# A change to a kernel

A Trainium2 kernel in raw Bass. Each change is traced through the code before it is run; then its result is given, and at the end why.

## The inputs

From the reference program:

~~~python
D_MODEL = 1024
BATCH = 1
SEQ = 1024
DEPTH = 1
DEC_BATCH = 8
DEC_SEQ = 16
PAST_LEN = 512
CHUNK = 64
N_HEADS = 8
HEAD_DIM = 64
ATTN_WIDTH = N_HEADS * HEAD_DIM
LRU_WIDTH = D_MODEL - ATTN_WIDTH
LRU_BLOCKS = 8
LRU_BLOCK_DIM = LRU_WIDTH // LRU_BLOCKS
CONV_W = 4
RGLRU_C = 8.0
D_FF = 4 * D_MODEL
Q_BLOCK = 128
EPS = 1e-6
ATTN_SCALE = 1.0 / math.sqrt(HEAD_DIM)
SPLITS = (ATTN_WIDTH, 2 * ATTN_WIDTH, 3 * ATTN_WIDTH, 3 * ATTN_WIDTH + N_HEADS,
          3 * ATTN_WIDTH + N_HEADS + LRU_WIDTH)
IN_WIDTH = 3 * ATTN_WIDTH + N_HEADS + 2 * LRU_WIDTH
kernel_name = "hymba_fox_rglru_streaming_step"
_drawn_inputs = setup_inputs
def setup_inputs(seed: int = 0) -> dict:
    key = jax.random.key(seed)
    ks = jax.random.split(key, 32)
    f32 = jnp.float32
    nrm = lambda k, shape, s: jax.random.normal(k, shape, f32) * s
    u = jax.random.uniform(ks[14], (DEPTH, LRU_WIDTH), f32, 0.9, 0.999)
    return {
        "x_prompt": nrm(ks[0], (BATCH, SEQ, D_MODEL), 1.0),
        "x_sample": nrm(ks[1], (DEC_BATCH, DEC_SEQ, D_MODEL), 1.0),
        "cache_k": nrm(ks[2], (DEPTH, DEC_BATCH, PAST_LEN, N_HEADS, HEAD_DIM), 1.0),
        "cache_v": nrm(ks[3], (DEPTH, DEC_BATCH, PAST_LEN, N_HEADS, HEAD_DIM), 1.0),
        "cache_logf": jax.nn.log_sigmoid(3.0 + nrm(ks[4], (DEPTH, DEC_BATCH, PAST_LEN, N_HEADS), 1.0)),
        "state_h": nrm(ks[5], (DEPTH, DEC_BATCH, LRU_WIDTH), 0.5),
        "state_conv": nrm(ks[6], (DEPTH, DEC_BATCH, CONV_W - 1, LRU_WIDTH), 1.0),
        "ln1": 1.0 + nrm(ks[7], (DEPTH, D_MODEL), 0.02),
        "w_in": nrm(ks[8], (DEPTH, D_MODEL, IN_WIDTH), D_MODEL ** -0.5),
        "b_f": 3.0 + nrm(ks[9], (DEPTH, N_HEADS), 0.5),
        "q_gain": 1.0 + nrm(ks[10], (DEPTH, HEAD_DIM), 0.02),
        "k_gain": 1.0 + nrm(ks[11], (DEPTH, HEAD_DIM), 0.02),
        "conv_w": nrm(ks[12], (DEPTH, CONV_W, LRU_WIDTH), CONV_W ** -0.5),
        "conv_b": nrm(ks[13], (DEPTH, LRU_WIDTH), 0.02),
        "w_gate_a": nrm(ks[15], (DEPTH, LRU_BLOCKS, LRU_BLOCK_DIM, LRU_BLOCK_DIM), LRU_BLOCK_DIM ** -0.5),
        "b_gate_a": nrm(ks[16], (DEPTH, LRU_WIDTH), 0.1),
        "w_gate_x": nrm(ks[17], (DEPTH, LRU_BLOCKS, LRU_BLOCK_DIM, LRU_BLOCK_DIM), LRU_BLOCK_DIM ** -0.5),
        "b_gate_x": nrm(ks[18], (DEPTH, LRU_WIDTH), 0.1),
        "lru_lambda": jnp.log(u) - jnp.log1p(-u),
        "g_attn_out": 1.0 + nrm(ks[19], (DEPTH, ATTN_WIDTH), 0.02),
        "g_lru_out": 1.0 + nrm(ks[20], (DEPTH, LRU_WIDTH), 0.02),
        "w_out": nrm(ks[21], (DEPTH, D_MODEL, D_MODEL), D_MODEL ** -0.5),
        "ln2": 1.0 + nrm(ks[22], (DEPTH, D_MODEL), 0.02),
        "w_up": nrm(ks[23], (DEPTH, D_MODEL, D_FF), D_MODEL ** -0.5),
        "w_down": nrm(ks[24], (DEPTH, D_FF, D_MODEL), D_FF ** -0.5),
    }
def setup_inputs(seed=0):
    import zlib
    import numpy as np
    out = dict(_drawn_inputs(seed))
    spreads = {}
    factors = {'q_gain': 5.587, 'k_gain': 2.759, 'g_attn_out': 5.538, 'g_lru_out': 5.747, 'ln2': 3.722}
    for name, (base, spread) in spreads.items():
        noise = np.random.default_rng([zlib.crc32(name.encode()), seed]).standard_normal(out[name].shape)
        drawn = base * np.exp(spread * noise) if base else spread * noise
        out[name] = __import__('jax').numpy.asarray(drawn.astype(out[name].dtype))
    for name, factor in factors.items():
        out[name] = (out[name] * factor).astype(out[name].dtype)
    return out
~~~

## The kernel

This version passes the check below. Parts that the changes do not touch are left out, as marked.

~~~python
from contextlib import ExitStack
import numpy as np
import concourse.bass as bass
from concourse import mybir
F32 = mybir.dt.float32
F32R = mybir.dt.float32r
BF16 = mybir.dt.bfloat16
ALU = mybir.AluOpType
ACT = mybir.ActivationFunctionType
AX_X = mybir.AxisListType.X
P = 128
D = 1024
SEQ = 1024
DEC_B = 8
DEC_T = 16
PAST = 512
H = 8
# ... lines 18 to 23 left out
T_ALL = SEQ + DEC_B * DEC_T
NT = T_ALL // P
KC = D // P
# ... lines 27 to 32 left out
XR_COL = F_COL + H
YG_COL = XR_COL + LW
# ... lines 35 to 39 left out
KP = PAST // P
KEYS = PAST + P
# ... lines 42 to 44 left out
SPAN = 4 * P
# ... lines 46 to 49 left out
def streaming_step(nc, x_prompt, x_sample, cache_k, cache_v, cache_logf, state_h, state_conv, ln1, w_in, b_f,
# ... lines 51 to 53 left out
                   k_sample, v_sample, logf_sample, h_sample, conv_sample):
    ctx = ExitStack()
    def sem(name):
        return ctx.enter_context(nc.semaphore(name))
    def sb(scope, name, shape, dt=F32):
        return scope.enter_context(nc.sbuf_tensor(name, shape, dt))
    h_hi = sb(ctx, "h_hi", [P, KC, T_ALL], F32R)
    h_lo = sb(ctx, "h_lo", [P, KC, T_ALL], F32R)
    under = ExitStack()
    x_in = sb(under, "x_in", [P, 3, D])
    ln1_b = sb(under, "ln1_b", [P, D])
    rows = sb(under, "rows", [ROWS, LW])
    over = ExitStack()
    x_more = sb(over, "x_more", [P, 3, D])
    x_pad = sb(over, "x_pad", [P, 128])
    cc = sb(over, "cc", [64, KEYS])
    c_mid = sb(over, "c_mid", [64, KEYS], BF16)
    over.close()
    k_c = sb(over, "k_c", [P, 2, KP, P])
    v_c = sb(over, "v_c", [P, 4, KP, P])
    over.close()
    keys_first = sb(over, "keys_first", [P, 2, KP, P])
    pt = sb(over, "pt", [P, 6, SPAN])
    o_own = sb(over, "o_own", [P, 2, P])
    over.close()
    cp = sb(over, "cp", [H, SEQ])
    c_row = sb(over, "c_row", [40, SEQ], F32R)
    f_rows = sb(over, "f_rows", [2 * H, T_ALL])
    over.close()
    under.close()
    mix = sb(ctx, "mix", [P, KC, T_ALL])
    ident = sb(ctx, "ident", [P, P])
    ones_col = sb(ctx, "ones_col", [P, 1])
# ... lines 87 to 98 left out
    c_past = sb(front, "c_past", [P, 2, KEYS], BF16)
# ... lines 100 to 113 left out
    probs = sb(cross, "probs", [P, 2, KEYS])
    pts = sb(cross, "pts", [P, KEYS])
# ... lines 116 to 123 left out
    ones_w = sb(cross, "ones_w", [64, 512])
    cc_new = sb(cross, "cc_new", [64, DEC_T])
    c_new = sb(cross, "c_new", [64, DEC_T])
# ... lines 127 to 144 left out
    q_blocks = sb(pair, "q_blocks", [P, DEC_B, 2, DEC_T])
# ... lines 146 to 162 left out
    spad = sb(lru, "spad", [P, DEC_B, 3 + DEC_T])
# ... lines 164 to 194 left out
    psum = ctx.enter_context(nc.psum_tensor("psum", [P, 8, 512], F32))
    c_dram = nc.dram_tensor("c_scratch", [H, 2, SEQ], F32).ap()
# ... lines 197 to 201 left out
    past_summed = sem("past_summed")
# ... lines 203 to 222 left out
    c_turned = sem("c_turned")
    c_own_ready = sem("c_own_ready")
    c_scanned = sem("c_scanned")
    c_split = sem("c_split")
    c_saved = sem("c_saved")
    c_past_ready = sem("c_past_ready")
    operands_set = sem("operands_set")
# ... lines 230 to 270 left out
    dve_step = sem("dve_step")
# ... lines 272 to 314 left out
    def head_rows(hp):
        return slice(hp * DH, (hp + 1) * DH)
    SHIFT_ROWS = (slice(96, 100), slice(32, 36))
    DECAY_ROWS = (slice(64, 66), slice(0, 2))
    def turned_banks(t):
        if t == NT - 1:
            return 0, 1, slice(0, P)
        return (2, 3, slice(t * P, (t + 1) * P)) if t < 4 else (0, 1, slice((t - 4) * P, (t - 3) * P))
# ... lines 323 to 333 left out
    EARLY = 3
# ... lines 335 to 381 left out
    class Steps:
        def __init__(self, eng, s):
            self.eng, self.s, self.n, self.base = eng, s, 0, 0
        def did(self, ins):
            ins.then_inc(self.s, 1)
            self.n += 1
        def link(self, ins):
            self.did(ins)
            self.eng.wait_ge(self.s, self.base + self.n)
# ... lines 391 to 395 left out
    with nc.allow_non_contiguous_dma(reason="narrow columns of small arrays"), nc.Block() as block:
        @block.sync
        def _(sp):
# ... lines 399 to 450 left out
            def lru_weights(c, u):
                at = (XR_COL, YG_COL)[u] + c * P
                sp.dma_start(raw[:, u, :].rearrange("p (k n) -> p k n", k=KC),
                             w_in_k[:, :, at:at + P]).then_inc(raw_in[u], 16)
# ... lines 455 to 468 left out
            def decay_rows(p):
                for hp in range(2):
                    sp.dma_start(KA[DECAY_ROWS[hp], hp, :].bitcast(F32), c_dram[2 * p + hp]).then_inc(c_rows_in, 16)
            def duplicates(p, g):
                n = slice(g * SPAN, (g + 1) * SPAN)
# ... lines 474 to 487 left out
            def quotients(p):
                sp.wait_ge(den_inverted, p + 1)
                sp.dma_start(share_dram[p].rearrange("a (b n) -> (a b) n", n=16), den_cols[:, 0, :]).then_inc(shares_saved, 16)
                sp.wait_ge(shares_saved, 16 * p + 16)
                if p >= 1:
                    sp.wait_ge(mix_shared, p)
                for hp in range(2):
                    sp.dma_start(shares[head_rows(hp), :].rearrange("p (a n) -> p a n", a=2),
                                 share_dram[p, 2 * hp:2 * hp + 2, :][None].to_broadcast([DH, 2, SPAN])
                                 ).then_inc(shares_in, 16)
            def pair_transfers(p):
                last = p == PAIRS - 1
                keys_out(p, 0)
# ... lines 501 to 506 stand in the diff
                keys_out(p, 2)
                if p >= 1:
                    quotients(p - 1)
                    for b in range(2):
                        past_keys(p, b)
# ... lines 512 to 523 stand in the diff
                for t in range(5, NT):
                    keys_out(p, t)
                    if t == 6 and not last:
                        for j in range(4):
                            sp.wait_ge(w_lo, 4 * p + j + 1)
                            pair_weights(p + 1, j)
                    if t == 6 and last:
                        for u in range(2):
                            sp.wait_ge(w_lo, 4 * p + u + 1)
                            lru_weights(0, u)
                if p == 0:
                    sp.wait_ge(c_past_ready, 1)
                    for b in range(2):
                        past_keys(0, b)
# ... lines 538 to 548 left out
                if not last:
                    decay_rows(p + 1)
# ... lines 551 to 636 left out
        def _(pool):
# ... lines 638 to 641 left out
            n.link(nc.gpsimd.memset(ones_w[:], 1.0))
# ... lines 643 to 656 left out
            n.link(nc.gpsimd.memset(c_past[:], 0.0))
            x_rstd_of(1)
            n.link(nc.gpsimd.memset(block_of[:], 1.0))
            n.link(nc.gpsimd.affine_select(block_of[:], block_of[:], [[-DEC_T, DEC_B]], ALU.is_ge, 0.0, base=0,
                                           channel_multiplier=1))
            n.link(nc.gpsimd.affine_select(block_of[:], block_of[:], [[DEC_T, DEC_B]], ALU.is_ge, 0.0,
                                           base=DEC_T - 1, channel_multiplier=-1))
# ... lines 664 to 670 left out
            def one_rows(hp):
                n.link(nc.gpsimd.memset(QA[DECAY_ROWS[hp], hp, :].bitcast(F32), 1.0))
                nc.gpsimd.memset(KA[SHIFT_ROWS[hp], hp, :].bitcast(F32), 1.0).then_inc(operands_set, 1)
                pool.wait_ge(operands_set, hp + 1)
# ... lines 675 to 689 left out
            n.link(nc.gpsimd.affine_select(er, er, [[-2, PAIRS], [-8, DEC_B], [-1, 2], [0, DEC_T]], ALU.not_equal,
                                           1.0, base=0, channel_multiplier=1))
            x_rstd_of(8)
            n.link(nc.gpsimd.affine_select(er, er, [[-2, PAIRS], [-8, DEC_B], [-1, 2], [0, DEC_T]], ALU.not_equal,
                                           1.0, base=-64, channel_multiplier=1))
            n.link(nc.gpsimd.tensor_copy(e_row[:].rearrange("p a m -> p (a m)"), build[:]))
            def sample_mask(g):
                for hp, fill in enumerate((-(2.0 ** 50), 2.0 ** 50)):
                    v = build[:, hp * P:(hp + 1) * P].rearrange("p (b t) -> p b t", b=DEC_B)
                    n.link(nc.gpsimd.memset(build[:, hp * P:(hp + 1) * P], 0.0))
                    n.link(nc.gpsimd.affine_select(v, v, [[-32, DEC_B], [-1, DEC_T]], ALU.is_ge, fill,
                                                   base=P * g - DEC_T * hp, channel_multiplier=1))
                    n.link(nc.gpsimd.affine_select(v, v, [[32, DEC_B], [0, DEC_T]], ALU.is_ge, fill,
                                                   base=DEC_T * (hp + 1) - 1 - P * g, channel_multiplier=-1))
# ... lines 704 to 741 left out
            def t1(b):
                for k in range(2):
                    pool.wait_ge(raw_in[2 + k], RAW_DOWN + 16 * b + 16)
                combined(nc.gpsimd.tensor_tensor(raw[:, 2, SPAN:], raw[:, 2, SPAN:], raw[:, 2, 0:SPAN], ALU.subtract),
                         wd_combined, 4 * b + 1)
            def combine_early(b):
                a11, a12, a21, a22 = up[:, 0, :], up[:, 1, :], up[:, 2, :], up[:, 3, :]
                b11, b21, first, b22 = raw[:, 2, 0:SPAN], raw[:, 3, 0:SPAN], raw[:, 2, SPAN:], raw[:, 3, SPAN:]
# ... lines 750 to 752 left out
                combined(nc.gpsimd.tensor_tensor(b22, b22, first, ALU.subtract), wd_combined, 4 * b + 2)
                combined(nc.gpsimd.tensor_tensor(a21, a11, a21, ALU.subtract), u_combined, 8 * b + 2)
                combined(nc.gpsimd.tensor_tensor(a11, a22, a11, ALU.subtract), u_combined, 8 * b + 3)
                combined(nc.gpsimd.tensor_tensor(a12, a12, a11, ALU.subtract), u_combined, 8 * b + 4)
                combined(nc.gpsimd.tensor_tensor(b11, b22, b11, ALU.subtract), wd_combined, 4 * b + 3)
                combined(nc.gpsimd.tensor_tensor(b21, b21, b22, ALU.subtract), wd_combined, 4 * b + 4)
            def late_lo(b, n, lo, hi, src):
                pool.wait_ge(u_rounded, 9 * b + n)
                combined(nc.gpsimd.tensor_tensor(lo, src, hi.bitcast(F32), ALU.subtract), late_ready, 5 * b + n - 4)
            def combine_late(b):
# ... lines 763 to 766 left out
                combined(nc.gpsimd.tensor_tensor(a21, a11, a21, ALU.subtract), u_combined, 8 * b + 6)
                combined(nc.gpsimd.tensor_tensor(a11, a22, a11, ALU.subtract), u_combined, 8 * b + 7)
                combined(nc.gpsimd.tensor_tensor(a12, a12, a11, ALU.subtract), u_combined, 8 * b + 8)
# ... lines 770 to 772 left out
            def up_lo(b):
                pool.wait_ge(wu_rounded, 2 * b + 2)
                combined(nc.gpsimd.tensor_tensor(wu_lo[:, 1, :, :].rearrange("p k n -> p (k n)"), raw[:, 1, :],
                                                 wu_hi[:, 1, :, :].rearrange("p k n -> p (k n)").bitcast(F32),
                                                 ALU.subtract), wu1_ready, b + 1)
# ... lines 778 to 787 left out
            for i, (lo, hi, src) in enumerate((
# ... lines 789 to 792 left out
                nc.gpsimd.tensor_tensor(lo, src, hi.bitcast(F32), ALU.subtract).then_inc(late_ready, 1)
        @block.scalar
        def _(act):
# ... lines 796 to 813 left out
            def first_stage(i):
# ... lines 815 to 825 left out
                    act.wait_ge(wf_in, 16)
                    nc.scalar.copy(wf[:, :, 0, :], wf_raw[:]).then_inc(wf_split, 1)
                    square(4)
                    turn_hi(3)
                if i == 1:
                    square(5)
                    turn_hi(4)
                    square(6)
                    turn_hi(5)
                    square(7)
                    forget_rows(0)
                    turn_hi(6)
                    square(8)
# ... lines 839 to 844 stand in the diff
            def lru_hi(c, u):
                act.wait_ge(raw_in[u], RAW_LRU + 16 * c + 16)
                nc.scalar.copy(wl_hi[:, u, :, :].rearrange("p k n -> p (k n)"), raw[:, u, :]).then_inc(w_hi, 1)
            def sample_past(p, b):
                act.wait_ge(kc_turned, DEC_B * p + b + 1)
                if b >= 4:
                    act.wait_ge(s_scores, 2 * p + 1)
                nc.scalar.copy(kts[:, b % 4, :], psum[:, past_bank(b), :]).then_inc(kts_a, 1)
            def sample_exp(p, g):
                act.wait_ge(s_top, 2 * p + g + 1)
                nc.scalar.activation(probs[:, g, :], two_banks(S_SCORES)[:, 0:KEYS], ACT.Exp,
                                     bias=neg_top[:, g:g + 1], accum_out=den[:, g:g + 1]).then_inc(s_exp, 1)
            def sample_turned(p, g):
# ... lines 858 to 860 left out
                nc.scalar.copy(pts[:, 0:PAST], psum[:, weights_bank(g), :]).then_inc(s_pta, 1)
# ... lines 862 to 881 left out
            def pair_act(p):
                last = p == PAIRS - 1
                def high(t, n_tiles, hp):
                    r, n = head_rows(hp), slice(t * P, (t + n_tiles) * P)
                    qb, kb, _ = turned_banks(t)
                    at = slice((t % 4) * P, (t % 4 + n_tiles) * P)
                    act.wait_ge(qk_turned, NT * p + t + n_tiles)
                    nc.scalar.activation(QA[r, hp, n], psum[r, qb, at], ACT.Copy, scale=qgain[r, 0:1]).then_inc(hi_done, 1)
                    nc.scalar.copy(KA[r, hp, n], psum[r, kb, at]).then_inc(hi_done, 1)
# ... lines 891 to 899 left out
                for t in range(NT):
# ... lines 901 to 907 left out
                    if p == 0 and t == 4:
                        act.wait_ge(small_in, 16 * SMALL)
                        act.wait_ge(operands_set, 2)
# ... lines 911 to 930 left out
                if p == 0:
                    act.wait_ge(c_past_ready, 1)
# ... lines 933 to 1003 left out
            def tile(t):
                return slice(t * P, (t + 1) * P)
# ... lines 1006 to 1150 left out
        def _(dve):
            d = Steps(dve, dve_step)
            def tile(t):
                return slice(t * P, (t + 1) * P)
# ... lines 1155 to 1161 left out
            def turn_lo(t):
                for b in range(2):
                    dve.wait_ge(h_hi_ready, 2 * t + b + 1)
                    at = (slice(None), slice(4 * b, 4 * b + 4), tile(t))
                    nc.vector.tensor_tensor(h_lo[at], psum[:, x_bank(t) + b, :].rearrange("p (k n) -> p k n", k=4),
                                            h_hi[at].bitcast(F32), ALU.subtract).then_inc(h_lo_ready, 1)
            nc.vector.memset(q_blocks[:], 0.0)
            def pair_lo(p, j):
                dve.wait_ge(w_hi, 4 * p + j + 1)
                nc.vector.tensor_tensor(wp_lo[:, 2 * j:2 * j + 2, :].rearrange("p k n -> p (k n)"), raw[:, j, 0:2 * PW3],
                                        wp_hi[:, 2 * j:2 * j + 2, :].rearrange("p k n -> p (k n)").bitcast(F32),
                                        ALU.subtract).then_inc(w_lo, 1)
            def lru_lo(c, u):
                dve.wait_ge(w_hi, V_LRU + 2 * c + u + 1)
                nc.vector.tensor_tensor(wl_lo[:, u, :, :].rearrange("p k n -> p (k n)"), raw[:, u, :],
                                        wl_hi[:, u, :, :].rearrange("p k n -> p (k n)").bitcast(F32),
                                        ALU.subtract).then_inc(w_lo, 1)
            def first_stage(i):
                if i == 0:
                    for t in range(5):
# ... lines 1182 to 1187 left out
                        if t == 2:
# ... lines 1189 to 1191 left out
                            nc.vector.tensor_tensor(wf[:, :, 1, :], wf_raw[:], wf[:, :, 0, :].bitcast(F32),
                                                    ALU.subtract).then_inc(wf_ready, 1)
                if i == 1:
                    x_mean_of(5)
                    dve.wait_ge(small_in, 16 * SMALL)
                    nc.vector.tensor_scalar(qgain[:], qgain[:], DH ** -0.5, None, ALU.mult)
                    dve.wait_ge(rows_turned, 1)
                    nc.vector.tensor_copy(param[:, :, 0:ROWS], psum[:, 5, 0:LC * ROWS].rearrange(
                        "p (c r) -> p c r", c=LC)).then_inc(params_copied, 1)
                    turn_lo(3)
                    x_norm(5)
                if i == 2:
                    for t in (6, 7, 8):
                        x_mean_of(t)
                        turn_lo(t - 2)
                        x_norm(t)
# ... lines 1208 to 1215 stand in the diff
                nc.vector.tensor_tensor_scan(cc[:, 0:PAST], ones_w[:], psum[0:64, 2, :], 0.0, ALU.mult,
                                             ALU.add).then_inc(past_summed, 1)
            def forget_sizes():
                dve.wait_ge(f_turned, 1)
                f_in = psum[:, 0, 0:2 * NT * H].rearrange("p (t a h) -> p t a h", a=2, h=H)
                l_rows = l_in[:, 0:NT * H].rearrange("p (t h) -> p t h", h=H)
                d.link(nc.vector.tensor_tensor(l_rows, f_in[:, :, 0, :], bf_b[:, None, :].to_broadcast([P, NT, H]), ALU.add))
                d.did(nc.vector.tensor_tensor(l_rows, l_rows, f_in[:, :, 1, :], ALU.add))
                d.link(nc.vector.tensor_copy(l_in[:, NT * H:NL], param[:, :, R_LAM]))
                nc.vector.scalar_tensor_tensor(l_e[:], l_in[:], -1.0, l_in[:], ALU.mult, ALU.max).then_inc(l_abs, 1)
            def forget_values():
                dve.wait_ge(l_exp, 1)
                d.link(nc.vector.tensor_scalar(l_s[:], l_e[:], 2.0, None, ALU.add))
                d.link(nc.vector.reciprocal(l_q[:], l_s[:]))
                d.link(nc.vector.tensor_tensor(l_s[:], l_e[:], l_q[:], ALU.mult))
                d.link(nc.vector.tensor_tensor(l_q[:], l_s[:], l_s[:], ALU.mult))
                d.link(nc.vector.tensor_scalar(l_f[:], l_q[:], 1.0 / 15, None, ALU.mult))
                for odd in (13, 11, 9, 7, 5, 3):
                    d.link(nc.vector.scalar_tensor_tensor(l_f[:], l_f[:], 1.0 / odd, l_q[:], ALU.add, ALU.mult))
                d.link(nc.vector.scalar_tensor_tensor(l_e[:], l_f[:], 1.0, l_s[:], ALU.add, ALU.mult))
                d.link(nc.vector.tensor_scalar(l_in[:], l_in[:], 0.0, None, ALU.min))
                nc.vector.scalar_tensor_tensor(l_f[:], l_e[:], -2.0, l_in[:], ALU.mult, ALU.add).then_inc(logf_ready, 1)
                dve.wait_ge(logf_ready, 1)
                dve.wait_ge(operands_set, 2)
                nc.vector.tensor_tensor(lf_own[:], l_f[:, None, (NT - 1) * H:NT * H].to_broadcast([P, DEC_B, H]),
                                        block_of[:, :, None].to_broadcast([P, DEC_B, H]), ALU.mult).then_inc(c_own_ready, 1)
                nc.vector.tensor_scalar(param[:, :, R_SP4], l_f[:, NT * H:NL], -4.0, None, ALU.mult)
# ... lines 1243 to 1252 stand in the diff
                d.link(nc.vector.tensor_scalar(c_row[0:H, :], cp[:], -1.0, None, ALU.mult))
                nc.vector.scalar_tensor_tensor(c_row[32:32 + H, :], cp[:], -1.0, c_row[0:H, :].bitcast(F32),
                                               ALU.mult, ALU.subtract).then_inc(c_split, 1)
            def own_sums():
                dve.wait_ge(c_turned, 3)
# ... lines 1258 to 1276 stand in the diff
                nc.vector.reciprocal(den_cols[:, 0, :], den_cols[:, 0, :]).then_inc(den_inverted, 1)
            def share_out(p):
                dve.wait_ge(shares_in, 32 * p + 32)
                dve.wait_ge(o_copied, 2 * p + 2)
                nc.vector.tensor_tensor(mix[:, p, 0:SEQ], mix[:, p, 0:SEQ], shares[:], ALU.mult).then_inc(mix_shared, 1)
            def sample_past(p, b):
                dve.wait_ge(kc_turned, DEC_B * p + b + 1)
                if b >= 4:
                    dve.wait_ge(s_scores, 2 * p + 1)
                nc.vector.tensor_copy(kts[:, b % 4, :], psum[:, past_bank(b), :]).then_inc(kts_b, 1)
            def sample_top(p, g):
                dve.wait_ge(s_scores, 2 * p + g + 1)
                d.link(nc.vector.reduce_max(top[:, g:g + 1], two_banks(S_SCORES)[:, 0:KEYS], AX_X))
                nc.vector.tensor_scalar(neg_top[:, g:g + 1], top[:, g:g + 1], -1.0, None, ALU.mult).then_inc(s_top, 1)
            def sample_turned(p, g):
# ... lines 1292 to 1294 left out
                nc.vector.tensor_copy(pts[:, PAST:], psum[:, weights_bank(g) + 1, 0:P]).then_inc(s_ptb, 1)
# ... lines 1296 to 1312 left out
            def pair_dve(p):
# ... lines 1314 to 1331 left out
                def low_queries(t, hp):
                    r, other, g = head_rows(hp), head_rows(1 - hp), t // 4
                    dve.wait_ge(hi_done, HI_PAIR * p + (2 * hp + 2 if g == 0 else 2 * hp + 10))
                    nc.vector.scalar_tensor_tensor(cross_qk[other, g, 0, hp, :], psum[r, turned_banks(t)[0], :], qgain[r, 0:1],
                                                   QA[r, hp, g * SPAN:(g + 1) * SPAN].bitcast(F32),
                                                   ALU.mult, ALU.subtract).then_inc(lo_done, 1)
                def low_keys(t, hp):
                    r, g = head_rows(hp), t // 4
                    nc.vector.tensor_tensor(cross_qk[r, g, 1, hp, :], psum[r, turned_banks(t)[1], :],
                                            KA[r, hp, g * SPAN:(g + 1) * SPAN].bitcast(F32), ALU.subtract).then_inc(lo_done, 1)
# ... lines 1342 to 1360 left out
                def add_weights(u):
                    for hp in range(2):
# ... lines 1363 to 1367 left out
                        if kt == 1:
                            if p >= 1:
                                dve.wait_ge(mix_shared, p)
                            first = pt[:, (s - 2) % 6, :]
                        else:
                            dve.wait_ge(w_added, W_ADDS * p + added_with(s) - 2)
                            first = acc
                        nc.vector.tensor_tensor(acc, first, pt[:, s % 6, 0:a1 - a0], ALU.add).then_inc(w_added, 1)
# ... lines 1376 to 1397 left out
                for t in range(NT):
                    if p == 0 and t < 2:
                        first_stage(2 * t)
                    if p >= 1:
                        samples_meanwhile(p - 1, t)
                    if t == 5:
                        if p == 0:
                            dve.wait_ge(consts_ready, 3)
                            dve.wait_ge(stored, 16 * NT)
                        for hp in range(2):
                            low_queries(0, hp)
                            low_keys(0, hp)
                    bounds_ahead(t)
                    if t == NT - 1:
# ... lines 1412 to 1417 stand in the diff
                    norm(t)
# ... lines 1419 to 1429 stand in the diff
                        share_out(p - 1)
                low_queries(4, 1)
                low_keys(4, 1)
                bound(0, 6)
                bound(0, 7)
                bound(1, 6)
                shift(0, 1)
                bound(1, 7)
                shift(1, 1)
                denominators(0)
                add_weights(5)
                dve.wait_ge(qk_turned, NT * p + NT)
                nc.vector.tensor_copy(k_own[:], psum[:, 1, 0:P]).then_inc(lo_done, 1)
# ... lines 1443 to 1462 left out
            starts = slice(SEQ, T_ALL, DEC_T)
            def chunk(c, last):
# ... lines 1465 to 1473 left out
                d.did(nc.vector.tensor_scalar(xc[:, 0:SEQ], xpad[:, 3:], pc[:, 3:4], pc[:, R_CONVB:R_CONVB + 1],
# ... lines 1475 to 1477 left out
                for j in (2, 1, 0):
                    d.did(nc.vector.scalar_tensor_tensor(xc[:, 0:SEQ], xpad[:, j:j + SEQ], pc[:, j:j + 1], xc[:, 0:SEQ],
                                                         ALU.mult, ALU.add))
                    d.link(nc.vector.scalar_tensor_tensor(xcs, spad[:, :, j:j + DEC_T], pc[:, j:j + 1], xcs,
                                                          ALU.mult, ALU.add))
                nc.vector.tensor_copy(h_keep[:, c, 9:12], xpad[:, SEQ:SEQ + 3])
                nc.vector.tensor_copy(h_keep[:, c, 12:36].rearrange("p (b j) -> p b j", b=DEC_B),
                                      spad[:, :, DEC_T:]).then_inc(xc_ready, 1)
# ... lines 1486 to 1492 left out
                if last:
                    dve.wait_ge(early_hi, 1)
                    nc.vector.tensor_tensor(h_lo[:, 0:LC, 0:EARLY * P], mix[:, 0:LC, 0:EARLY * P],
                                            h_hi[:, 0:LC, 0:EARLY * P].bitcast(F32), ALU.subtract).then_inc(early_lo, 1)
# ... lines 1497 to 1508 left out
                d.did(nc.vector.tensor_tensor(ti[:, starts], ti[:, starts], ah[:], ALU.add))
# ... lines 1510 to 1513 left out
                nc.vector.tensor_copy(h_keep[:, c, 1:9], xc[:, SEQ + DEC_T - 1:T_ALL:DEC_T])
# ... lines 1515 to 1518 left out
            def out_lo(j):
# ... lines 1520 to 1524 left out
                nc.vector.scalar_tensor_tensor(wo_lo(j), raw[:, wo_raw(j)[0], :], param[:, j % LC, r:r + 1],
                                               wo_hi(j).bitcast(F32), ALU.mult, ALU.subtract).then_inc(wo_ready, 1)
# ... lines 1527 to 1540 left out
            def mix_lo_of(t):
                dve.wait_ge(mix_hi, t + 1)
                at = slice(LC if t < EARLY else 0, KC)
                nc.vector.tensor_tensor(h_lo[:, at, tile(t)], mix[:, at, tile(t)], h_hi[:, at, tile(t)].bitcast(F32),
                                        ALU.subtract).then_inc(mix_lo, 1)
# ... lines 1546 to 1552 left out
            for t in range(NT):
# ... lines 1554 to 1556 left out
                elif t == NT - 1:
                    for c in range(2):
                        dve.wait_ge(wu_rounded, c + 1)
                        nc.vector.tensor_tensor(wu_lo[:, c, :, :].rearrange("p k n -> p (k n)"), raw[:, c, :],
                                                wu_hi[:, c, :, :].rearrange("p k n -> p (k n)").bitcast(F32),
                                                ALU.subtract).then_inc((wu_ready, wu1_ready)[c], 1)
                dve.wait_ge(xe_in[t % 2], 16 * (t // 2) + 16)
                dve.wait_ge(mix_rs, t + 1)
                for half in range(2):
                    dve.wait_ge(out_done, 2 * t + half + 1)
                    at = mix[:, 4 * half:4 * half + 4, tile(t)]
                    if half == 0:
                        dve.wait_ge(mix_lo, t + 1)
                    d.link(nc.vector.scalar_tensor_tensor(
                        at, psum[:, out_banks(t, half)[0], :].rearrange("p (k n) -> p k n", n=P), rs2[:, t % 2, 0:1],
                        x_e[:, t % 2, 4 * half:4 * half + 4, :], ALU.mult, ALU.add))
                    last = nc.vector.scalar_tensor_tensor(
                        at, psum[:, out_banks(t, half)[1], :].rearrange("p (k n) -> p k n", n=P), rs2[:, t % 2, 1:2], at,
# ... lines 1575 to 1582 left out
                for u in ([t - 1] if t else []) + ([t] if t == NT - 1 else []):
                    if u == t:
                        h2_of(dve, t)
                    for b in range(2):
                        dve.wait_ge(h2_hi, 2 * u + b + 1)
                        at = (slice(None), slice(4 * b, 4 * b + 4), tile(u))
                        nc.vector.tensor_tensor(h_lo[at], psum[:, H2 + b, :].rearrange("p (k n) -> p k n", k=4),
                                                h_hi[at].bitcast(F32), ALU.subtract).then_inc(h2_lo, 1)
# ... lines 1591 to 1593 left out
            def up_lo(b):
                dve.wait_ge(wu_rounded, 2 * b + 1)
                nc.vector.tensor_tensor(wu_lo[:, 0, :, :].rearrange("p k n -> p (k n)"), raw[:, 0, :],
                                        wu_hi[:, 0, :, :].rearrange("p k n -> p (k n)").bitcast(F32),
                                        ALU.subtract).then_inc(wu_ready, 1)
            def down_lo(b, slot, src, n):
                dve.wait_ge(wd_rounded, 7 * b + n)
                nc.vector.tensor_tensor(wd_lo[:, slot, :], src, wd_hi[:, slot, :].bitcast(F32),
                                        ALU.subtract).then_inc(wd_ready, 1)
            def u_lo(b, n, lo, hi, src):
                dve.wait_ge(u_rounded, 9 * b + n)
                nc.vector.tensor_tensor(lo, src, hi.bitcast(F32), ALU.subtract).then_inc(u_ready, 1)
# ... lines 1606 to 1626 left out
            def add_s1(b, q):
                t1, t2 = PAIR_TILES[q]
                add(b, PAIR_AT[q] + 1, t2, 0, ALU.subtract)
# ... lines 1630 to 1636 left out
            def add_s3(b, q):
                t1, t2 = PAIR_TILES[q]
                add(b, PAIR_AT[q] + 5, t2, 1, own=adds_of(PAIR_AT[q]) + 6)
                add(b, PAIR_AT[q] + 5, t1, 1, ALU.subtract, additions=1, own=adds_of(PAIR_AT[q]) + 7)
            def add_a22(b, q):
                add(b, PAIR_AT[q] + 6, PAIR_TILES[q][1], 0)
            def part(q):
                t1, t2 = PAIR_TILES[q]
                for t, half in ((t1, 1), (t2, 0)):
                    nc.vector.tensor_tensor(half_of(t, half), half_of(t, half), half_of(t2, 1), ALU.subtract).then_inc(x1_parted, 1)
# ... lines 1647 to 1731 left out
        def _(pe):
            def split_product(out, hi, lo, r_hi, r_lo, n, first=True, end=True):
                for k in range(n):
                    nc.tensor.matmul(out, hi(k), r_hi(k), start=first and k == 0, stop=False)
# ... lines 1736 to 1738 left out
            def tile(t):
                return slice(t * P, (t + 1) * P)
# ... lines 1741 to 1750 left out
            def first_stage(i):
# ... lines 1752 to 1754 left out
                if i == 1:
                    turn(3)
                    turn(4)
                    pe.wait_ge(small_in, 16 * SMALL)
                    for c in range(LC):
                        last = nc.tensor.transpose(psum[:, 5, c * ROWS:(c + 1) * ROWS], rows[:, c * P:(c + 1) * P],
                                                   ident[0:ROWS, 0:ROWS])
                    last.then_inc(rows_turned, 1)
                    turn(5)
                    forgets(0)
                    turn(6)
                    forgets(1)
                    turn(7)
                    pe.wait_ge(f_copied, 1)
                    for kt in range(KP):
# ... lines 1770 to 1776 stand in the diff
                pe.wait_ge(h_lo_ready, 6 * g + 6)
                for k in range(KC):
                    both = wf[:, k, :, :].rearrange("p a h -> p (a h)")
                    nc.tensor.matmul(psum[0:2 * H, f_bank(g), 0:GN], both, h_hi[:, k, n], start=k == 0, stop=False)
                    last = nc.tensor.matmul(psum[0:2 * H, f_bank(g), 0:GN], both, h_lo[:, k, n], start=False, stop=k == KC - 1)
                last.then_inc(f_done, 1)
            def turn_inputs():
                pe.wait_ge(f_copied, G)
                for t in range(NT):
                    last = nc.tensor.transpose(psum[:, 0, 2 * t * H:2 * (t + 1) * H], f_rows[:, t * P:(t + 1) * P],
                                               ident[0:2 * H, 0:2 * H])
                last.then_inc(f_turned, 1)
            def turn_forgets():
# ... lines 1790 to 1793 left out
                last.then_inc(c_turned, 1)
                pe.wait_ge(c_own_ready, 1)
                nc.tensor.matmul(psum[0:64, 1, 0:P], lf_own[:].rearrange("p b h -> p (b h)"), ident[:],
                                 start=True, stop=True).then_inc(c_turned, 1)
# ... lines 1798 to 1809 left out
            def score_streams(p, g):
                past, new = psum[:, S_SCORES, 0:PAST], psum[:, S_SCORES + 1, 0:P]
# ... lines 1812 to 1817 left out
                nc.tensor.matmul(past, rows_of, c_past[:, 0, 0:PAST], start=True, stop=False)
                nc.tensor.matmul(past, rows_of, c_past[:, 1, 0:PAST], start=False, stop=False)
                nc.tensor.matmul(new, rows_of, c_past[:, 0, PAST:], start=True, stop=False)
                nc.tensor.matmul(new, rows_of, c_past[:, 1, PAST:], start=False, stop=False)
# ... lines 1822 to 1826 left out
                for b in range(4):
                    last = nc.tensor.matmul(psum[b * 32:(b + 1) * 32, S_SCORES, 0:PAST],
# ... lines 1829 to 1831 left out
            def turn_stream_probs(p, g):
# ... lines 1833 to 1839 left out
                nc.tensor.transpose(psum[:, bank + 1, 0:P], probs[:, g, PAST:KEYS], ident[:]).then_inc(s_turned, 1)
            def stream_values(p, g):
# ... lines 1842 to 1845 left out
                nc.tensor.matmul(psum[:, bank, 0:P], pts[:, PAST:], v_own[:], start=True, stop=False)
# ... lines 1847 to 1872 left out
            def pair_pe(p):
# ... lines 1874 to 1891 left out
                def turn_qk(t):
                    pe.wait_ge(qk_ready, NT * p + t + 1)
                    if t == 0 and p == 0:
                        pe.wait_ge(past_summed, 1)
# ... lines 1896 to 1905 left out
                    at = slice((t % 4) * P, (t % 4 + 1) * P)
                    nc.tensor.transpose(psum[:, qb, at], qk[:, t % 3, 0:P], ident[:])
                    nc.tensor.transpose(psum[:, kb, at], qk[:, t % 3, P:2 * P], ident[:]).then_inc(qk_turned, 1)
                def bound(hp, t):
# ... lines 1910 to 1922 left out
                    for part in range(t // 4 + 1):
                        keys = slice(part * SPAN, min((t + 1) * P, (part + 1) * SPAN))
# ... lines 1925 to 1986 left out
                                                start=True, stop=True)
                    last.then_inc(den_done, 1)
                def bounds_amid(t, quarter):
                    if (t, quarter) == (6, 1):
                        bound(0, 2)
                        bound(0, 3)
                    if (t, quarter) == (7, 1):
                        bound(1, 1)
                        bound(1, 2)
                    if (t, quarter) == (7, 2):
                        bound(1, 3)
                        bound(0, 4)
                    if (t, quarter) == (8, 1):
# ... lines 2000 to 2008 stand in the diff
                        turn_qk(7)
                for t in range(NT):
# ... lines 2011 to 2016 stand in the diff
                        turn_qk(t - 1)
                    if t == 5:
                        bound(0, 0)
                        bound(0, 1)
                    if t == 6:
                        turn_tops(0, 0)
                        bound(1, 0)
                    if t == 7:
                        turn_tops(1, 0)
                scores(0)
                scores(1)
                bound(1, 5)
                meanwhile = {0: (0, 6), 1: (0, 7), 2: (1, 6)}
# ... lines 2030 to 2056 left out
            def chunk(c):
                banks = lru_banks(c)
                for u in range(2):
                    pe.wait_ge(w_lo, V_LRU + 2 * c + u + 1)
                    for g in range(G):
                        n = slice(g * GN, (g + 1) * GN)
# ... lines 2063 to 2097 left out
            def out_part(t, half, part, k0, k1):
                n = slice(half * SPAN, (half + 1) * SPAN)
# ... lines 2100 to 2103 left out
                at = LC * part + k0
                return split_product(psum[:, out_banks(t, half)[part], :],
                                     lambda k: h_hi[:, at + k, tile(t)], lambda k: h_lo[:, at + k, tile(t)],
                                     lambda k: wo_hi(at + k)[:, n], lambda k: wo_lo(at + k)[:, n],
# ... lines 2108 to 2146 left out
            def up_part(b, m, k0, k1):
                g, c = m // 2, m % 2
                n = slice(g * GN, (g + 1) * GN)
# ... lines 2150 to 2157 left out
            def first_unit(m):
                g, c = m // 2, m % 2
                n = slice(g * GN, (g + 1) * GN)
# ... lines 2161 to 2172 left out
            def product(bank, u_hi, u_lo, w, first, end):
                nc.tensor.matmul(psum[:, bank, :], u_hi, wd_hi[:, w, :], start=first, stop=False)
# ... lines 2175 to 2178 left out
            def combination(b, q, n, u, w):
                n += PAIR_AT[q]
                bank_free(b, n)
                if q < 3:
                    at = slice(q * P, (q + 1) * P)
                    product(product_bank(n), u1_hi[:, u, at], u1_lo[:, u, at], w, True, True).then_inc(down_done, 1)
# ... lines 2185 to 2257 left out
            def last_down():
# ... lines 2259 to 2261 left out
                for i, t in enumerate(LAST_TILES):
# ... lines 2263 to 2266 left out
                    for half in range(2):
                        n = 2 * i + half
                        pe.wait_ge(y_added, 1 + ADDS * b + (n - 4 if n >= 5 else 0))
                        for k in range(2):
                            w = ((W_B11, W_T1), (W_B21, W_B22))[k][half]
                            if t < 6:
                                u, at = ((U_A11, U_A12), (U_S3, U_S1))[t // 3][k], slice(t % 3 * P, (t % 3 + 1) * P)
                                end = product(product_bank(n), u1_hi[:, u, at], u1_lo[:, u, at], w, k == 0, k == 1)
# ... lines 2275 to 2292 left out
_OUTS = [(1, SEQ, D), (DEC_B, DEC_T, D), (1, 1, SEQ, H, DH), (1, 1, SEQ, H, DH), (1, 1, SEQ, H), (1, 1, LW),
         (1, 1, CW - 1, LW), (1, DEC_B, DEC_T, H, DH), (1, DEC_B, DEC_T, H, DH), (1, DEC_B, DEC_T, H),
         (1, DEC_B, LW), (1, DEC_B, CW - 1, LW)]
def kernel(**inputs):
# ... lines 2297 to 2300 left out
    ins = [nc.dram_tensor(f"in_{name}_dram", list(arrays[f"in_{name}_dram"].shape), F32, kind="ExternalInput")
# ... lines 2302 to 2307 left out
~~~

## The check

Each version is built for the chip and then run in the instruction-level simulator with its race detector on. The run must end, and the outputs must be finite and agree with the reference within bounds. A version can fail by a data race, a semaphore race, a deadlock, NaN or inf, wrong values, a read of memory that it has not written, or a refusal by the build. The simulator fills memory that was never written with NaN and refuses most reads of bytes that still belong to an earlier tile.

## Change 1, to the kernel above

~~~diff
--- before.py
+++ after.py
@@ -501,6 +501,13 @@
                 if p >= 1:
                     denominators(p - 1)
                 keys_out(p, 1)
+                if p == 0:
+                    sp.wait_ge(c_split, 1)
+                    sp.dma_start(c_dram[:, 0, :], c_row[0:H, :].bitcast(F32)).then_inc(c_saved, 16)
+                    sp.dma_start(c_dram[:, 1, :], c_row[32:32 + H, :].bitcast(F32)).then_inc(c_saved, 16)
+                    sp.wait_ge(c_saved, 32)
+                    sp.wait_ge(operands_set, 2)
+                    decay_rows(0)
                 if p >= 1:
                     sp.wait_ge(s_scores, 2 * p)
                     past_values(p - 1, 1)
@@ -512,12 +519,6 @@
                 keys_out(p, 3)
                 keys_out(p, 4)
                 if p == 0:
-                    sp.wait_ge(c_split, 1)
-                    sp.dma_start(c_dram[:, 0, :], c_row[0:H, :].bitcast(F32)).then_inc(c_saved, 16)
-                    sp.dma_start(c_dram[:, 1, :], c_row[32:32 + H, :].bitcast(F32)).then_inc(c_saved, 16)
-                    sp.wait_ge(c_saved, 32)
-                    sp.wait_ge(operands_set, 2)
-                    decay_rows(0)
                     sp.wait_ge(stored, 16 * n_stored)
                     sp.wait_ge(consts_ready, 3)
                 duplicates(p, 0)
@@ -839,6 +840,7 @@
                     forget_rows(1)
                     turn_hi(7)
                     turn_hi(8)
+                if i == 2:
                     forget_rows(2)
                     act.wait_ge(l_abs, 1)
                     nc.scalar.activation(l_e[:], l_e[:], ACT.Exp, scale=-1.0).then_inc(l_exp, 1)
@@ -1208,8 +1210,7 @@
                     past_sums()
                     turn_lo(7)
                     turn_lo(8)
-                    forget_sizes()
-                    forget_values()
+                    past_parts(0)
             def past_sums():
                 dve.wait_ge(c_turned, 1)
                 dve.wait_ge(consts_ready, 1)
@@ -1243,10 +1244,12 @@
                 nc.vector.tensor_scalar(param[:, :, R_NSP4], l_f[:, NT * H:NL], 4.0, None, ALU.mult)
                 d.link(nc.vector.tensor_scalar(param[:, :, R_HBGA:R_HBGX + 1], param[:, :, R_BGA:R_BGX + 1], 0.5, None,
                                                ALU.mult))
-            def prompt_sums():
-                dve.wait_ge(c_turned, 2)
-                d.link(nc.vector.tensor_tensor_scan(cp[:, 0:SPAN], ones_w[0:H, :], psum[0:H, 6, :], 0.0,
-                                                    ALU.mult, ALU.add))
+            def prompt_sums(half):
+                if half == 0:
+                    dve.wait_ge(c_turned, 2)
+                    d.link(nc.vector.tensor_tensor_scan(cp[:, 0:SPAN], ones_w[0:H, :], psum[0:H, 6, :], 0.0,
+                                                        ALU.mult, ALU.add))
+                    return
                 d.link(nc.vector.tensor_tensor_scan(cp[:, SPAN:], ones_w[0:H, :], psum[0:H, 7, :], cp[:, SPAN - 1:SPAN],
                                                     ALU.mult, ALU.add))
             def prompt_rows():
@@ -1258,19 +1261,29 @@
                 nc.vector.reduce_sum(c_new[:], psum[0:64, 1, 0:P].rearrange("p (b t) -> p t b", b=DEC_B),
                                      AX_X).then_inc(c_scanned, 1)
                 dve.wait_ge(c_scanned, 1)
+            def three_parts(at, first, rest):
+                hi_at, mid_at, lo_at = c_past[0:64, 0, at], c_past[64:P, 0, at], c_past[0:64, 1, at]
+                if first:
+                    d.link(nc.vector.tensor_scalar(hi_at, cc[:, at], -1.0, None, ALU.mult))
+                    d.link(nc.vector.scalar_tensor_tensor(cc[:, at], cc[:, at], -1.0, hi_at, ALU.mult, ALU.subtract))
+                    d.link(nc.vector.tensor_copy(c_mid[:, at], cc[:, at]))
+                if rest:
+                    d.did(nc.vector.tensor_copy(mid_at, c_mid[:, at]))
+                    d.link(nc.vector.tensor_tensor(cc[:, at], cc[:, at], c_mid[:, at], ALU.subtract))
+                    return nc.vector.tensor_copy(lo_at, cc[:, at])
+            def past_parts(half):
+                if half == 0:
+                    dve.wait_ge(past_summed, 1)
+                    d.link(nc.vector.tensor_copy(cc[:, PAST:PAST + 1], cc[:, PAST - 1:PAST]))
+                    three_parts(slice(0, PAST), True, False)
+                else:
+                    d.link(three_parts(slice(0, PAST), False, True))
             def sample_sums():
-                dve.wait_ge(past_summed, 1)
-                d.link(nc.vector.tensor_tensor_scan(cc_new[:], ones_w[:, 0:DEC_T], c_new[:], cc[:, PAST - 1:PAST],
+                d.link(nc.vector.tensor_tensor_scan(cc_new[:], ones_w[:, 0:DEC_T], c_new[:], cc[:, PAST:PAST + 1],
                                                     ALU.mult, ALU.add))
                 d.link(nc.vector.tensor_copy(cc[:, PAST:].rearrange("p (b t) -> p b t", b=DEC_B),
                                              cc_new[:, None, :].to_broadcast([64, DEC_B, DEC_T])))
-                hi_at, mid_at, lo_at = c_past[0:64, 0, :], c_past[64:P, 0, :], c_past[0:64, 1, :]
-                d.link(nc.vector.tensor_scalar(hi_at, cc[:], -1.0, None, ALU.mult))
-                d.link(nc.vector.scalar_tensor_tensor(cc[:], cc[:], -1.0, hi_at, ALU.mult, ALU.subtract))
-                d.link(nc.vector.tensor_copy(c_mid[:], cc[:]))
-                d.did(nc.vector.tensor_copy(mid_at, c_mid[:]))
-                d.link(nc.vector.tensor_tensor(cc[:], cc[:], c_mid[:], ALU.subtract))
-                nc.vector.tensor_copy(lo_at, cc[:]).then_inc(c_past_ready, 1)
+                three_parts(slice(PAST, KEYS), True, True).then_inc(c_past_ready, 1)
             def invert(p):
                 dve.wait_ge(den_cols_in, 32 * p + 32)
                 d.link(nc.vector.tensor_tensor(den_cols[:, 0, :], den_cols[:, 0, :], den_cols[:, 1, :], ALU.add))
@@ -1412,6 +1425,10 @@
                         low_queries(4, 0)
                         low_keys(4, 0)
                     mean(t)
+                    if p == 0 and t == 3:
+                        prompt_sums(1)
+                    if p == 0 and t == 4:
+                        sample_sums()
                     bounds_behind(t)
                     if p == 0 and t == 0:
                         first_stage(1)
@@ -1419,11 +1436,14 @@
                     if t == 6:
                         bound(1, 0)
                     if p == 0 and t == 1:
-                        prompt_sums()
+                        past_parts(1)
+                        forget_sizes()
+                        forget_values()
+                    if p == 0 and t == 2:
+                        prompt_sums(0)
+                    if p == 0 and t == 3:
                         prompt_rows()
                         own_sums()
-                    if p == 0 and t == 3:
-                        sample_sums()
                     if p >= 1 and t == 2:
                         invert(p - 1)
                     if p >= 1 and t == 4:
@@ -1770,7 +1790,6 @@
                         last = nc.tensor.transpose(psum[0:64, f_bank(0), kt * P:(kt + 1) * P], cl[:, kt, :], ident[:])
                     last.then_inc(c_turned, 1)
                     turn(8)
-                    forgets(2)
             def forgets(g):
                 n = slice(g * GN, (g + 1) * GN)
                 pe.wait_ge(wf_ready, 1)
@@ -2000,9 +2019,9 @@
                         bound(1, 4)
                         bound(0, 5)
                 def amid(t, quarter):
-                    if p == 0 and (t, quarter) == (1, 0):
+                    if p == 0 and (t, quarter) == (2, 0):
                         turn_inputs()
-                    if p == 0 and (t, quarter) == (2, 2):
+                    if p == 0 and (t, quarter) == (3, 2):
                         turn_forgets()
                     bounds_amid(t, quarter)
                     if (t, quarter) == (8, 2):
@@ -2011,6 +2030,8 @@
                     if p == 0:
                         first_stage(t)
                     project(t, amid)
+                    if p == 0 and t == 1:
+                        forgets(2)
                     if p >= 1:
                         samples_meanwhile(p - 1, t)
                     if 1 <= t < 8:
~~~

### Trace

1. The diff, hunk by hunk.
 - SP: the `c_row` to `c_dram` stores, `c_saved` 32, `operands_set` 2 and `decay_rows(0)` move from after `keys_out(p, 4)` to after `keys_out(p, 1)`.
 - ACT: `forget_rows(2)` and the `l_abs`/`l_exp` step move under `if i == 2`.
 - DVE `first_stage(2)`: `forget_sizes`/`forget_values` leave and `past_parts(0)` enters.
 - DVE: `prompt_sums` is split by halves (bank 6, bank 7).
 - DVE: `three_parts`, `past_parts` and `sample_sums` split the writes of `cc`, `c_mid`, `c_past` at column 512.
 - DVE loop: `prompt_sums(1)` after `mean(3)`, `sample_sums` after `mean(4)`; at the ends of trips, `past_parts(1)` and the forget work at 1, `prompt_sums(0)` at 2, `prompt_rows`/`own_sums` at 3.
 - PE: `forgets(2)` leaves `first_stage(1)`; `turn_inputs` goes from (1,0) to (2,0), `turn_forgets` from (2,2) to (3,2); `forgets(2)` now follows `project(1)`.

2. SP: can the wait `sp.wait_ge(c_split, 1)` block something that DVE needs first? `c_split` now comes at the end of DVE trip 3, after `norm(3)`. The ring is `qk[:, t % 3, ...]`, so tile 3 takes slot 0, whose reader on SP is `keys_out(0)`. Tiles 0 and 1 are out before the wait; `keys_out(2)` frees slot 2, first rewritten by tile 5. The body of `keys_out` is left out, but a ring of three does not ask for tile 2 here. Nothing printed closes a cycle.

3. SP: the removed block carried waits `c_split`, `c_saved` 32 and `operands_set` 2; all three travel with it. `decay_rows(0)` writes `KA` rows 64:66 and 0:2. Pool's `one_rows` writes the shift rows 96:100 and 32:36, different partitions, and `operands_set` 2 still precedes. `c_saved` 32 means that both stores have landed, as the Trainium skill's DMA page requires of a full count, before `c_dram` is read back.

4. Dependency ring of the forget path. PE: `project(1)`, then `forgets(2)` waiting `h_lo_ready` 6*2+6 = 18. DVE gives 18 with `turn_lo(8)` in `first_stage(2)`, at the top of trip 1, before `mean(1)`. ACT's `turn_hi(8)` remains in `i == 1`. Then `forget_rows(2)` raises `f_copied` to 3; PE's `turn_inputs` in `project(2)` raises `f_turned`; DVE at the end of trip 1 raises `l_abs`; ACT raises `l_exp`; DVE finishes `logf_ready`. PE uses it in `turn_forgets` at (3,2), DVE reads `c_turned` 2 at the end of trip 2. Each engine reaches its wait without needing a later item of its own, provided ACT runs `first_stage(2)` before it needs `project(2)`.

5. Does ACT call `first_stage(2)` at all? The call is in left-out lines 901 to 907. PE calls `first_stage(t)` for every trip with `p == 0`, and the former version had the same pattern with ACT's stage 1 feeding `turn_inputs` inside `project(1)`. The deciding line is not printed; no failure follows from printed text.

6. `c_past` memset. The old parts were written after `dve.wait_ge(operands_set, 2)`, which lies after Pool's `memset(c_past[:], 0.0)`. `past_parts(0)` now writes `c_past[0:64, 0, 0:512]` in `first_stage(2)`, before that wait. Does anything else order them? Pool links the memset, so it completes, then runs `x_rstd_of(1)` and later `x_rstd_of(8)`. DVE runs `x_norm(8)` in the same `first_stage(2)` before `past_parts(0)`. The normalization of tile 8 needs that rstd; its wait, which is in left-out lines, gives the order. The suspicion closes on this chain.

7. The carried sum. `past_parts(0)` first does `tensor_copy(cc[:, PAST:PAST + 1], cc[:, PAST - 1:PAST])`, linked, before `three_parts(slice(0, PAST), ...)` turns columns 0:512 into residuals. `sample_sums` reads column 512 as the scan's initial value, links, and only then writes `cc[:, PAST:]`. Both writes of 512 and its read are in order. Columns 0:512 and 512:640 of `c_past` are all covered, hi, mid and lo, before `c_past_ready`. In `three_parts`, `did` on the mid copy is followed by a linked subtraction, whose wait counts both; the returned low copy is linked or signals `c_past_ready`.

8. Overlaid bytes. In the `over` region `x_more` is 12288 bytes and `x_pad` 512, so `cc` is at 12800 to 15360 and `c_mid` at 15360 to 16640. `cp`, `c_row`, `f_rows` take 0 to 12800, so they never touch `cc`. `k_c` and `v_c` end at 12288. `pt` covers 4096 to 16384 and `o_own` 16384 to 17408, overlapping both; ACT has `act.wait_ge(c_past_ready, 1)` and SP the same before `past_keys(0, b)`. DVE raises `c_past_ready` after all its uses of `cp`, `c_row`, `cc` and `c_mid`. `f_rows` was read by PE before `f_turned`.

9. Split scan. `prompt_sums(0)` waits `c_turned` 2 and reads bank 6; `prompt_sums(1)` reads bank 7 with `cp[:, SPAN - 1:SPAN]`, already linked in trip 2. `prompt_rows` follows at the end of trip 3, with `cp` complete. `own_sums` reads bank 1 after `c_turned` 3. Banks 0 and 1 are next written by `turn_qk(4)`, which waits for `qk_ready` 5, that is for `norm(4)`, after `own_sums`. Bank 0 was read by `forget_sizes` in trip 1. `bound` begins at trip 5, after the same `qk_ready`. These orders hold.

10. `forgets(2)` and `turn_qk(0)`. Formerly `turn_inputs` in `project(1)` waited `f_copied` 3 before `turn_qk(0)` wrote banks 2 and 3. Now `turn_qk(0)` follows `forgets(2)` with only the printed `past_summed` wait. For the banks of groups 0 and 1, `h_lo_ready` 18 stands behind ACT's `turn_hi(8)`, which follows `forget_rows(1)`, so those reads are over. For group 2 it matters whether `f_bank(2)` is 2 or 3: ACT would be reading that bank while PE overwrites it. `f_bank` and lines 1896 to 1905 are left out. The explicit `past_summed` wait hints that the bank's last user was the cache transposition rather than `forgets(2)`. It stays open and is the main doubt.

11. Operands. Slices of `c_past` start at partition 0 or 64 as before, bf16 at even offsets; `cc[:, PAST:PAST + 1]` is a legal fp32 [64, 1] scalar. No tensor grows and no engine changes.

12. Weighing: the printed lines show the order moved, with sums and overlays intact. The riskiest new access is the early `past_parts(0)` write of `c_past`, closed by the rstd of tile 8 that follows Pool's linked memset. Residual risks are the unseen bank of `forgets(2)`, which would be a race, and the unseen ACT call. The forecast is a pass.

Verdict before the run: it passes the check (chance of passing: 64 in 100).

### Result

The version passed the check.

## Why change 1 passed

A near version failed with a data race:

~~~text
RaceCondition: Single-core race (core 0)
READ(ident) without proper synchronization with prior op WRITE(cc_rest) which is DVE instruction #51, but this READ is only synchronized with DVE instructions through #49.
Prior Instruction I-2427 : DVE TensorScalarPtr wait:S[dve_step]>=3 out=[dt.float32@cc_rest_set:[[640, 64], [1, 512]]] in=[dt.float32@cc_set:[[640, 64], [1, 512]], -1, dt.bfloat16@c_past_set:[[1280, 64], [1, 512]]] op0=AluOpType.mult reverse0=False op1=AluOpType.subtract reverse1=False apply_transpose=False is_tensor_scalar_addr=False is_scalar_tensor_tensor=True is_tensor_tensor_scan=False negate_second_output=False  update:S[dve_step]++1
[cut]
~~~

From that version to this one:

~~~diff
--- before.py
+++ after.py
@@ -69,5 +69,4 @@
     cc = sb(over, "cc", [64, KEYS])
     c_mid = sb(over, "c_mid", [64, KEYS], BF16)
-    cc_rest = sb(over, "cc_rest", [64, KEYS])
     over.close()
     k_c = sb(over, "k_c", [P, 2, KP, P])
@@ -1267,18 +1266,19 @@
                 if first:
                     d.link(nc.vector.tensor_scalar(hi_at, cc[:, at], -1.0, None, ALU.mult))
-                    d.link(nc.vector.scalar_tensor_tensor(cc_rest[:, at], cc[:, at], -1.0, hi_at, ALU.mult, ALU.subtract))
-                    d.link(nc.vector.tensor_copy(c_mid[:, at], cc_rest[:, at]))
+                    d.link(nc.vector.scalar_tensor_tensor(cc[:, at], cc[:, at], -1.0, hi_at, ALU.mult, ALU.subtract))
+                    d.link(nc.vector.tensor_copy(c_mid[:, at], cc[:, at]))
                 if rest:
                     d.did(nc.vector.tensor_copy(mid_at, c_mid[:, at]))
-                    d.link(nc.vector.tensor_tensor(cc_rest[:, at], cc_rest[:, at], c_mid[:, at], ALU.subtract))
-                    return nc.vector.tensor_copy(lo_at, cc_rest[:, at])
+                    d.link(nc.vector.tensor_tensor(cc[:, at], cc[:, at], c_mid[:, at], ALU.subtract))
+                    return nc.vector.tensor_copy(lo_at, cc[:, at])
             def past_parts(half):
                 if half == 0:
                     dve.wait_ge(past_summed, 1)
+                    d.link(nc.vector.tensor_copy(cc[:, PAST:PAST + 1], cc[:, PAST - 1:PAST]))
                     three_parts(slice(0, PAST), True, False)
                 else:
                     d.link(three_parts(slice(0, PAST), False, True))
             def sample_sums():
-                d.link(nc.vector.tensor_tensor_scan(cc_new[:], ones_w[:, 0:DEC_T], c_new[:], cc[:, PAST - 1:PAST],
+                d.link(nc.vector.tensor_tensor_scan(cc_new[:], ones_w[:, 0:DEC_T], c_new[:], cc[:, PAST:PAST + 1],
                                                     ALU.mult, ALU.add))
                 d.link(nc.vector.tensor_copy(cc[:, PAST:].rearrange("p (b t) -> p b t", b=DEC_B),
~~~

The easiest place to break is where the early half of the past sums keeps its residual until `past_parts(1)` at the end of the same trip, because the overlaid `over` region has little room.

From the declarations, with tensors packed back to back and LW = 512 as in the reference, `x_in`, `ln1_b` and `rows` take 12288 + 4096 + 2048 = 18432 bytes. `mix` takes 8 × 1152 × 4 = 36864 from the same base, so `ident` starts 18432 bytes into `over`. There `cc` ends at 15360 and `c_mid` at 16640, leaving 1792 bytes.

The near version's `cc_rest` needs 2560, so it runs from 16640 to 19200. Its columns 0:512 end at 18688 and cover the first 256 bytes of `ident`. That is the message: I-2427 writes `cc_rest`, and a READ(ident) is ordered with DVE only through #49, while the write is #51. The reader is cut, likely a PE transpose.

This version keeps the residual in `cc` itself: `scalar_tensor_tensor(cc[:, at], cc[:, at], -1.0, hi_at, ...)`. That destroys column 511, which the later scan needs, so the linked `tensor_copy(cc[:, PAST:PAST + 1], cc[:, PAST - 1:PAST])` saves it first and `sample_sums` reads column 512 before rewriting it.

The deciding rule is the code's layout; the message confirms the overlap. The chip: not run.

The trace in hindsight. The forecast was right. Step 7 covers what the reuse of `cc` in place needs: the carry is copied to column 512, linked, before the residuals overwrite `cc`. Step 11's "No tensor grows" closes the layout side, though the trace did not work out that `over` has 18432 bytes before `ident`, the limit that the near version crossed.

Step 10 gives `past_summed` as the only printed wait before `turn_qk(0)`; `pe.wait_ge(qk_ready, NT * p + t + 1)` is printed there too, though the doubt about `f_bank(2)` stands without it. 

Steps 5, 6 and 10 rested on left-out lines: the ACT call of stage 2, the wait for tile 8's rstd, and `f_bank(2)`. Step 9's claim about the next writer of banks 0 and 1 also depends on unprinted bank uses. The pass settles for the simulator that ACT's stage 2 runs without deadlock and that `turn_qk(0)` does not race with `forget_rows(2)`.

To carry over. When a change splits a computation over an overlaid SBUF region, add up the region's bytes to the first live tensor beyond it before accepting a new temporary. When a buffer is instead reused in place, check that any element needed later is saved first.
